# A change to a kernel

A Trainium2 kernel in raw Bass. Each change is traced through the code before it is run; then its result is given, and at the end why.

## The inputs

From the reference program:

~~~python
D_MODEL = 1024
BATCH = 1
SEQ = 1024
DEPTH = 2
GRID_W = 64
CTX_LEN = 256
MIX_WIDTH = D_MODEL
F_GROUPS = 4
F_CH = MIX_WIDTH // 2 // F_GROUPS
F_WIDTH = F_GROUPS * F_CH
H_DIFF = 4
DH = MIX_WIDTH // 2 // H_DIFF // 2
DV = 2 * DH
QK_WIDTH = H_DIFF * 2 * DH
ATT_WIDTH = H_DIFF * DV
F0 = 0
Q0 = F0 + F_WIDTH
K0 = Q0 + QK_WIDTH
V0 = K0 + QK_WIDTH
G0 = V0 + ATT_WIDTH
EVEN_IN = G0 + MIX_WIDTH
CONV_WIDTH = MIX_WIDTH
CONV_K = 3
ODD_IN = 4 * CONV_WIDTH
N_EVEN = (DEPTH + 1) // 2
N_ODD = DEPTH // 2
ROPE_BASE = 10000.0
Q_BLOCK = 128
EPS = 1e-6
ATTN_SCALE = DH ** -0.5
DEPTH_2 = 1
D_RG = D_MODEL
RG_BLOCK_W = 256
RG_BLOCKS = D_RG // RG_BLOCK_W
CONV_W = 4
RG_C = 8.0
HG_EXPAND = 128
HG_HEADS = D_MODEL // HG_EXPAND
HG_DK = HG_EXPAND
HG_DV = D_MODEL // HG_HEADS
HG_CHUNK = 32
F_MIN = 1e-30
D_FF = 4 * D_MODEL
NORM_EPS = 1e-6
SPLIT_SIZES = (D_RG, D_RG, HG_HEADS * HG_DK, HG_HEADS * HG_DK, HG_HEADS * HG_DV, HG_HEADS * HG_DV, D_MODEL, D_MODEL)
def setup_inputs(seed=0):
    out = dict(first_inputs(seed))
    for name, value in second_inputs(seed + 1).items():
        if name != "x":
            out[name + "_2"] = value
    return out
def setup_inputs(seed=0):
    import zlib
    import numpy as np
    out = dict(_drawn_inputs(seed))
    spreads = {}
    factors = {'even_q_norm': 8.0,
     'even_k_norm': 8.0,
     'even_lambda_q1': 8.0,
     'even_lambda_q2': 3.228,
     'even_subln': 6.681,
     'norm_mix_2': 7.257,
     'b_r_2': 45.131,
     'b_i_2': 35.306,
     'hg_norm_2': 24.88,
     'norm_mlp_2': 18.59,
     'norm_final_2': 7.419,
     'conv_b_2': 6.322}
    for name, (base, spread) in spreads.items():
        noise = np.random.default_rng([zlib.crc32(name.encode()), seed]).standard_normal(out[name].shape)
        drawn = base * np.exp(spread * noise) if base else spread * noise
        out[name] = __import__('jax').numpy.asarray(drawn.astype(out[name].dtype))
    for name, factor in factors.items():
        out[name] = (out[name] * factor).astype(out[name].dtype)
    return out
~~~

## The kernel

This version passes the check below. Parts that the changes do not touch are left out, as marked.

~~~python
import concourse.bass as bass
from concourse import mybir
import numpy as np
F32 = mybir.dt.float32
F32R = mybir.dt.float32r
I32 = mybir.dt.int32
ALU = mybir.AluOpType
ACT = mybir.ActivationFunctionType
AX = mybir.AxisListType
P = 128
D = 1024
N = 1024
NC = 256
NK = NC + N
KT = D // P
NT = N // P
GRID_W = 64
GROUPS = 4
HEADS = 4
DH = 64
# ... lines 21 to 82 left out
def build(nc, I, out_dram):
    names = {}
    def sem(name):
        if name not in names:
            names[name] = nc.alloc_semaphore(name)
        return names[name]
# ... lines 89 to 124 left out
    X = at("X", x0, [KT, N])
# ... lines 126 to 152 left out
    qT = at("qT", x0, [HEADS, N])
    kT = at("kT", x0 + 16 * KB, [HEADS, NK])
# ... lines 155 to 166 left out
    kl = at("kl", x0 + 16 * KB, [HEADS, NK], F32R)
    obig = at("obig", x0 + 56 * KB, [32, 2 * DH])
# ... lines 169 to 173 left out
    osq = at("osq", 63 * KB, [2, 2 * DH])
    acol = at("acol", x0 + 82 * KB, [3, 16])
    ocol = at("ocol", x0 + 82 * KB + 256, [96])
    osc = at("osc", t0, [2, 4, P])
    S0, S1, PT, OUT = 0, NK, 2 * NK, 3 * NK
    BLOCKS = HEADS * NT
# ... lines 180 to 182 left out
    def rows_in(b):
        return bank(4, P) if b in (BLOCKS - 3, BLOCKS - 2) else PS[:, OUT:OUT + P]
# ... lines 185 to 214 left out
    PS = nc.alloc_psum_tensor("PS", [P, 4096], F32)
    def acc(s):
        return PS[:, s * 1024:(s + 1) * 1024]
    def bank(b, n=512, off=0):
        return PS[:, b * 512 + off:b * 512 + off + n]
# ... lines 220 to 242 left out
    def sp_program(sp):
# ... lines 244 to 260 left out
        for h in range(2):
            c = slice(h * 512, h * 512 + 512)
            for j in range(4):
                sp.dma_start(X[:, 2 * j:2 * j + 2, c], xk[:, 2 * j:2 * j + 2, c]).then_inc(sem(f"x_loaded{h}{j}"), 16)
# ... lines 265 to 287 left out
                unit_at(base + n, P * (n if n < 8 else n - 6), m)
        for n in range(2):
            unit_at(BASE["eo"] + n, P * n, squares["eo"])
        sp.wait_ge(sem("s0_psum"), 3 * BLOCKS)
        sp.wait_ge(sem("s1_psum"), 3 * BLOCKS)
        for h in range(2):
            c = slice(h * 512, h * 512 + 512)
            sp.dma_start(X[:, :, c], xk[:, :, c]).then_inc(sem("x_back"), 16)
        projection_weights(BASE["eo"], squares["eo"], 2)
        units("oi", 8, [(1024, 128), (2048, 128), (3072, 128), (0, 128)], odd_in)
        projection_weights(BASE["oo"], squares["oo"])
        with sp.Fori(0, 4) as i:
            for j, off in enumerate([0, 128, 1024, 1152, None, None, 6144, 6272]):
                u = i * 8 + (BASE["rg"] + j)
                if off is None:
                    blk = sp.snap(i * 1)
                    m = (w_r, w_i)[j - 4]
                    unit_from(u, j % 2, Wraw[:, j % 2, 0:4, :].rearrange("p (k m) c -> p k (m c)", k=2),
                              m[:, bass.ds(blk, 1), :, :].rearrange("p b k m -> p (b k) m"))
                else:
                    col = sp.snap(i * 256 + off)
                    unit_from(u, j % 2, Wraw[:, j % 2, :, :], w_in2[:, :, bass.ds(col, P)])
        with sp.Fori(0, 4) as i:
            for j in range(10):
                col = sp.snap(i * 256 + ((2048, 3072, 4096, 5120, 7168)[j % 5] + 128 * (j // 5)))
                unit_from(i * 10 + (BASE["hg"] + j), j % 2, Wraw[:, j % 2, :, :], w_in2[:, :, bass.ds(col, P)])
        projection_weights(BASE["ho"], squares["ho"])
        for c in range(4):
            for j in range(8):
                unit_at(BASE["mlp"] + 16 * c + j, c * 1024 + j * P, w_up)
            if c < 3:
                for j in range(8):
                    unit_at(BASE["mlp"] + 16 * c + 8 + j, j * P, w_down[:, c, :, :])
        projection_weights(DOWN, w_down[:, 3, :, :])
        ok = out_dram.rearrange("p (k n) -> p k n", k=KT)
        for h in range(2):
            c = slice(h * 512, h * 512 + 512)
            for j in range(4):
                sp.wait_ge(sem("out_ready"), 8 * h + 2 * j + 2)
                sp.dma_start(ok[:, 2 * j:2 * j + 2, c], X[:, 2 * j:2 * j + 2, c]).then_inc(sem("stored"), 16)
        sp.wait_ge(sem("stored"), 16 * 8)
    def pool_program(pool):
        def split(u, slot, tiles=KT):
            pool.wait_ge(hi_ready, u + 1)
            pool.tensor_tensor(Wlo[:, slot, 0:tiles, :], Wraw[:, slot, 0:tiles, :],
                               Whi[:, slot, 0:tiles, :].bitcast(F32), ALU.subtract).then_inc(lo_ready, 1)
        def splits(a, b):
            with pool.Fori(0, (b - a) // 2) as i:
                for s in range(2):
                    split(i * 2 + (a + s), (a + s) % 2)
        pool.sem_inc(lo_ready, 2)
        splits(0, BASE["eo"])
        split(BASE["eo"], 0)
        pool.wait_ge(sem("gate_read"), 16)
        pool.wait_ge(acc_ready, LAST_GATE + 3)
        def scores_done(b):
            pool.wait_ge(sem("s0_psum"), 3 * (b + 1))
            pool.wait_ge(sem("s1_psum"), 3 * (b + 1))
        def keys_split(h):
            scores_done(h)
            pool.tensor_copy(kh[h][:, :], kT[:, h, :])
            pool.drain()
            pool.tensor_tensor(kl[:, h, :], kT[:, h, :], kh[h][:, :].bitcast(F32), ALU.subtract).then_inc(sem("kl_ready"), 1)
        def block_query(b):
            q = qT[:, b % HEADS, (b // HEADS) * P:(b // HEADS + 1) * P]
            if b >= 6:
                scores_done(b - 2)
# ... lines 355 to 372 stand in the diff
                k = (b - 9) // 2
                if b % 2:
                    pool.tensor_copy(Hh[:, k, :], Y[:, k, :])
                    pool.drain()
                else:
                    pool.tensor_tensor(Bh[:, k, :], Y[:, k, :], Hh[:, k, :].bitcast(F32), ALU.subtract).then_inc(sem("yf_split"), 1)
        splits(BASE["eo"] + 2, BASE["rg"])
        with pool.Fori(0, 4) as i:
            for j in range(8):
                split(i * 8 + (BASE["rg"] + j), j % 2, 4 if j in (4, 5) else KT)
        splits(BASE["hg"], UNITS)
    gate = lambda l: 24 * l + 16
    COPY, IDN, SQRT, SQUARE = ACT.Copy, ACT.Identity, ACT.Sqrt, ACT.Square
    def act_program(act):
        def split(u, slot, load, tiles=KT):
            act.wait_ge(w_loaded[slot], load)
            act.wait_ge(acc_ready, u + 1)
            act.activation(Whi[:, slot, 0:tiles, :], Wraw[:, slot, 0:tiles, :], COPY).then_inc(hi_ready, 1)
        def split_next(i, n, b, tiles=KT):
            b += 1
            if b < UNITS:
                split(i * n + b, b % 2, i * (8 * n) + 16 * (b // 2 + 1), tiles)
        def projection(i, base, shift):
            def square(n):
                evacuated(act, 0, 2, base + n)
                act.wait_ge(sem("sq_added"), 13 * i + (0 if n < 2 else max(n - 2, 1)))
                k, h = (n, 0) if n < 8 else (n - 6, 1)
                if n == 0:
                    act.activation(sacc[:, :, :].rearrange("p h n -> p (h n)"), X[:, 0, :], SQUARE).then_inc(sem("sq_ready"), 1)
                elif n == 1:
                    act.activation(sqs[:, :, :].rearrange("p h n -> p (h n)"), X[:, 1, :], SQUARE).then_inc(sem("sq_ready"), 1)
                else:
                    act.activation(sqs[:, n % 2, :], X[:, k, h * 512:h * 512 + 512], SQUARE).then_inc(sem("sq_ready"), 1)
            def root(h):
                act.wait_ge(sem("ss_psum"), 2 * i + h + 1)
                act.activation(Rn[:, h, :], bank(4 + h), SQRT, bias=EPSC, scale=1.0 / D).then_inc(sem("rms_root"), 1)
            def high(h, k):
                act.wait_ge(sem("tn_ready"), 16 * i + 8 * h + k + 1)
                act.activation(((Bh, Bh, Hh)[i])[:, k, h * 512:h * 512 + 512], tn[:, k % 2, :], IDN, bias=shift(k)).then_inc(sem("norm_hi"), 1)
            for n in range(14):
                split_next(0, 2, base + n + 1)
                square(n)
                if n == 7:
                    root(0)
                if 9 <= n < 13 and i < 3:
                    high(0, 2 * (n - 9))
                    high(0, 2 * (n - 9) + 1)
            root(1)
            if i < 3:
                for k in range(KT):
                    high(1, k)
        act.wait_ge(sem("params_loaded"), 16)
        act.wait_ge(sem("eps_set"), 1)
        act.activation(cs[:, :, 0], P1[:, COL1["c"]:COL1["c"] + 8], ACT.Silu).then_inc(sem("cs_ready"), 1)
        act.activation(cs[:, :, 1], P1[:, COL1["c_ctx"]:COL1["c_ctx"] + 8], ACT.Silu).then_inc(sem("cs_ready"), 1)
        act.wait_ge(sem("lb_shifted"), 1)
        act.activation(small[:, 0:8], small[:, 0:8], ACT.Exp).then_inc(sem("lb_exp"), 1)
        act.wait_ge(sem("lam_abs"), 1)
        act.activation(small[:, 32:40], small[:, 24:32], ACT.Exp, scale=-1.0).then_inc(sem("lam_exp"), 1)
        act.wait_ge(sem("lamsum"), 1)
        act.activation(small[:, 8:10], bank(0, 2), ACT.Exp).then_inc(sem("lamexp"), 1)
        for n in range(2 * KT):
            h, k = n // KT, n % KT
            act.wait_ge(sem(f"x_loaded{h}{k // 2}"), 16)
            if n == 12:
                act.wait_ge(sem("xsq_read"), 1)
            act.activation(xsq[:, n % 12, :], X[:, k, h * 512:h * 512 + 512], SQUARE).then_inc(sem("xsq_ready"), 1)
        split(0, 0, 16)
        for h in range(2):
            act.wait_ge(sem("xsq_read"), 2 * h + 2)
            act.activation(Rx[:, h * 512:h * 512 + 512], bank(4 + h), SQRT, bias=EPSC, scale=1.0 / D).then_inc(sem("x_root"), 1)
        def rows_out(j):
            act.wait_ge(sem("ada_psum"), 2 * j + 2)
            act.activation(mrow[:, :, :], PS[:, 6 * 512:8 * 512].rearrange("p (t n) -> p t n", t=2)[:, :, 0:256], COPY).then_inc(sem("m_copied"), 1)
        def high_half(n):
            k, c = n // 2, slice(n % 2 * 512, n % 2 * 512 + 512)
            act.wait_ge(sem("x_tn"), n + 1)
            act.activation(Hh[:, k, c], tnx[:, n % 4, :], IDN, bias=M[:, k, 0:1]).then_inc(sem("x_hi"), 1)
# ... lines 451 to 461 left out
        for k in range(KT):
# ... lines 463 to 466 left out
            act.activation(xsq[:, 4 + k % 4, 0:NC], Xc[:, k, :], SQUARE).then_inc(sem("csq_ready"), 1)
        act.wait_ge(sem("x_lo"), 2 * KT)
        act.dma_start(rope[:, :, :], nW["rope"].rearrange("p (a n) -> p a n", a=2)).then_inc(sem("rope_loaded"), 16)
        def context_root():
            act.wait_ge(sem("csq_read"), KT)
            act.activation(Rc[:, :], bank(6, NC), SQRT, bias=EPSC, scale=1.0 / D).then_inc(sem("c_root"), 1)
            act.dma_start(tok[:, :, :, :, :].rearrange("p h c a n -> p (h c a n)"), nW["token_dft"]).then_inc(sem("tok_loaded"), 16)
        def context_modulate():
            for k in range(KT):
# ... lines 476 to 478 left out
                act.activation(tnc[:, k % 2, :], Xc[:, k, :], IDN, scale=A0c[:, k:k + 1], bias=M[:, k, 1:2])
# ... lines 480 to 493 left out
        def qk_square(c):
# ... lines 495 to 497 left out
            act.activation(qsq[:, 0:N], acc(u % 2), SQUARE)
            if c >= 4:
                act.activation(qsq[:, N:NK], bank(6, NC), SQUARE)
# ... lines 501 to 505 left out
            act.activation((qraw if c < 4 else kraw)[:, c % 2, 0:N], acc(u % 2), COPY).then_inc(acc_free[u % 2], 1)
        def qk_root(c):
            act.wait_ge(sem("qssq"), c + 1)
            act.wait_ge(sem("qR_free"), c + 1)
            act.activation(qR[:, 0:N], bank(4, N), SQRT, bias=EPSC, scale=1.0 / DH)
            if c >= 4:
                act.activation(qR[:, N:NK], bank(7, NC), SQRT, bias=EPSC, scale=1.0 / DH)
            act.drain().then_inc(sem("qroot"), 1)
        def v_copy(c):
            u = BASE["v"] + c
            split_next(0, 2, u)
            got(act, 0, 2, u)
            if c:
                act.wait_ge(sem("v_psum"), c)
            act.activation(qsq[:, 0:N], acc(u % 2), COPY)
            act.activation(qsq[:, N:NK], bank(6, NC), COPY)
            act.drain().then_inc(acc_free[u % 2], 1)
        split_next(0, 2, 1)
        uf_out(0)
        uf_out(1)
        context_root()
        split_next(0, 2, 2)
        fold_copy(0)
        context_modulate()
        uf_out(2)
        split_next(0, 2, 3)
        fold_copy(1)
        fourier_out(0)
        uf_out(3)
        fold_copy(2)
        fourier_out(1)
        qk_square(0)
        fold_copy(3)
        fourier_out(2)
        qk_root(0)
        qk_square(1)
        fourier_out(3)
        for c in range(1, 7):
            qk_root(c)
            qk_square(c + 1)
        qk_root(7)
        for c in range(4):
            v_copy(c)
        act.wait_ge(sem("v_psum"), 4)
        act.wait_ge(sem("qR_free"), 9)
        with act.Fori(0, 2) as i:
            for s in range(2):
                split_next(i, 2, BASE["g"] + s)
                got(act, i, 2, BASE["g"] + s)
                act.wait_ge(sem("sg_free"), i * 2 + (s + 1))
                act.activation((qsq, qR)[s][:, 0:N], acc(s), ACT.Silu).then_inc(acc_free[s], 1)
        for u in range(BASE["g"] + 4, LAST_GATE):
            split_next(0, 2, u)
            got(act, 0, 2, u)
            act.activation(Y[:, u - BASE["g"], :], acc(u % 2), ACT.Silu).then_inc(acc_free[u % 2], 1)
        split_next(0, 2, LAST_GATE)
        def exps(b):
            for m in range(2):
                act.wait_ge(sem("negmax"), 2 * b + m + 1)
                if b >= 4 and m:
                    act.wait_ge(sem("weights_ready"), b - 1)
                act.activation(weights_of(b, m)[:, :], PS[:, (S0, S1)[m]:(S0, S1)[m] + NK], ACT.Exp,
                               bias=acol[:, b % 3, 5 + m:6 + m], accum_out=acol[:, b % 3, 7 + m:8 + m]).then_inc(sem("exp_ready"), 1)
        def weights_out(b):
            act.wait_ge(sem("pt_psum"), b + 1)
            if b:
                act.wait_ge(sem("o_psum"), b if b < BLOCKS - 2 else b - 1)
# ... lines 573 to 579 stand in the diff
                act.activation(Y[:, 7, :], bank(5, N), COPY).then_inc(acc_free[1], 1)
            if c == 3:
                split_next(0, 2, BASE["eo"])
            if c >= 4:
                output_out(c - 4)
            if c >= 3:
# ... lines 586 to 592 stand in the diff
            hd, c = n % HEADS, slice(n // HEADS * 512, n // HEADS * 512 + 512)
            act.wait_ge(sem("y_raw"), n + 1)
            act.activation(Hh[:, 4 + hd, c], Y[:, 4 + hd, c], COPY).then_inc(sem("y_hi"), 1)
        weights_out(29)
        output_out(28)
        act.drain()
        act.activation(Y[:, 7, :], Y[:, 7, :], ACT.Silu).then_inc(sem("g7_ready"), 1)
        weights_out(30)
        output_root(0)
        output_out(29)
        weights_out(31)
        output_out(30)
        y_high(0)
        y_high(1)
        output_out(31)
        y_high(2)
        output_root(1)
        for n in range(3, 8):
            y_high(n)
        projection(0, BASE["eo"], lambda k: M[:, 24 + k, 0:1])
        for i in range(8):
            b = BASE["oi"] + 4 * i
            if i:
                split_next(0, 2, b)
                act.wait_ge(acc_free[1], (b - 1) // 2 + 2)
                act.activation(Hh[:, i - 1, :], cv[:, :], COPY).then_inc(sem("yo_hi"), 1)
            got(act, 0, 2, b)
            split_next(0, 2, b + 1)
            act.wait_ge(sem("cgs_free"), i + 1)
            act.activation(cgs[:, :], acc(0), COPY).then_inc(acc_free[0], 1)
            split_next(0, 2, b + 2)
            got(act, 0, 2, b + 2)
            act.wait_ge(sem("osg_free"), i + 1)
            act.activation(sg[:, :], acc(0), ACT.Silu).then_inc(acc_free[0], 1)
            split_next(0, 2, b + 3)
        split_next(0, 2, BASE["oo"])
        evacuated(act, 0, 2, BASE["oo"] - 1)
        act.activation(Hh[:, 7, :], cv[:, :], COPY).then_inc(sem("yo_hi"), 1)
        projection(1, BASE["oo"], lambda k: ZERO[:, 0:1])
        for i in range(4):
            b = BASE["rg"] + 8 * i
            for m in range(2):
                if i and m == 0:
                    split_next(0, 2, b)
                got(act, 0, 2, b + m)
                split_next(0, 2, b + m + 1)
                act.wait_ge(sem("xp_free"), i * 2 + (m + 1))
                act.activation(xp[:, 3:3 + N], acc(m), COPY).then_inc(acc_free[m], 1)
                act.wait_ge(sem("xc_ready"), i * 2 + (m + 1))
                act.activation(xch[:, m, :], xc[:, m, :], COPY).then_inc(sem("xch_ready"), 1)
            for m in range(2):
                if m:
                    split_next(0, 2, b + 3, 4)
                got(act, 0, 2, b + 2 + m)
                act.wait_ge(sem("scan_done"), i * 2 + (m + 1))
                act.activation(gel[:, m, :], acc(m), ACT.Gelu_apprx_tanh).then_inc(acc_free[m], 1)
            split_next(0, 2, b + 4, 4)
            got(act, 0, 2, b + 4)
            act.activation(ra[:, 1, :], bank(4, N), ACT.Sigmoid, bias=P2[:, i * 2 + COL2["b_r_2"] + 1:i * 2 + COL2["b_r_2"] + 2]).then_inc(sem("rg_psum_read"), 1)
            act.activation(ra[:, 0, :], acc(0), ACT.Sigmoid, bias=P2[:, i * 2 + COL2["b_r_2"]:i * 2 + COL2["b_r_2"] + 1]).then_inc(acc_free[0], 1)
            split_next(0, 2, b + 5)
            got(act, 0, 2, b + 5)
            act.activation(Yr[:, i * 2 + 1, :], bank(6, N), ACT.Sigmoid, bias=P2[:, i * 2 + COL2["b_i_2"] + 1:i * 2 + COL2["b_i_2"] + 2]).then_inc(sem("rg_psum_read"), 1)
            act.activation(Yr[:, i * 2, :], acc(1), ACT.Sigmoid, bias=P2[:, i * 2 + COL2["b_i_2"]:i * 2 + COL2["b_i_2"] + 1]).then_inc(acc_free[1], 1)
            split_next(0, 2, b + 6)
            for m in range(2):
                act.drain()
                act.wait_ge(sem("ru_free"), i * 2 + (m + 1))
                act.activation(ru[:, :], ra[:, m, :], ACT.Tanh, scale=NSPL[:, i * 2 + m:i * 2 + m + 1])
                act.drain()
                act.activation(ra[:, m, :], ra[:, m, :], ACT.Exp, scale=SPL[:, i * 2 + m:i * 2 + m + 1]).then_inc(sem("a_ready"), 1)
# ... lines 664 to 673 left out
        def head_norm(h):
            act.wait_ge(sem("ho_psum"), h + 1)
            act.wait_ge(sem("gm_ready"), h + 1)
            act.activation(hg[:, :], bank(6, N), SQUARE).then_inc(sem("hosq"), 1)
            act.wait_ge(sem("hossq"), h + 1)
            act.activation(hroot, hss, SQRT, bias=EPSC, scale=1.0 / P).then_inc(sem("horoot"), 1)
# ... lines 680 to 687 left out
        def f_out(h):
# ... lines 689 to 697 left out
            act.activation(hk[:, :], acc(u % 2), ACT.Sigmoid, scale=-1.0).then_inc(acc_free[u % 2], 1)
# ... lines 699 to 754 left out
    def dve_program(dve):
        stt, tt, ts = dve.scalar_tensor_tensor, dve.tensor_tensor, dve.tensor_scalar
        def projection(i, base, add_to, gain, shift):
            H, L = ((Bh, Bl), (Bh, Bl), (Hh, Hl), (None, None))[i]
            def residual(n):
                u = base + n
                got(dve, 0, 2, u)
                if n < 2:
                    add_to(X[:, n, :], acc(u % 2), n).then_inc(acc_free[u % 2], 1)
                else:
                    k, h = (n, 0) if n < 8 else (n - 6, 1)
                    add_to(X[:, k, h * 512:h * 512 + 512], acc(u % 2)[:, 0:512], k).then_inc(acc_free[u % 2], 1)
            def add_square(n):
                dve.wait_ge(sem("sq_ready"), 14 * i + n + 1)
                if n == 1:
                    tt(sacc[:, :, :], sacc[:, :, :], sqs[:, :, :], ALU.add).then_inc(sem("sq_added"), 1)
                else:
                    h = 0 if n < 8 else 1
                    tt(sacc[:, h, :], sacc[:, h, :], sqs[:, n % 2, :], ALU.add).then_inc(sem("sq_added"), 1)
# ... lines 774 to 778 left out
            def scaled(h, k):
                c = slice(h * 512, h * 512 + 512)
                if i == 3:
                    stt(X[:, k, c], X[:, k, c], gain(k), Rn[:, h, :], ALU.mult, ALU.mult).then_inc(sem("out_ready"), 1)
                else:
                    stt(tn[:, k % 2, :], X[:, k, c], gain(k), Rn[:, h, :], ALU.mult, ALU.mult).then_inc(sem("tn_ready"), 1)
            def low(h, k):
                dve.wait_ge(sem("norm_hi"), 16 * i + 8 * h + k + 1)
                c = slice(h * 512, h * 512 + 512)
                stt(L[:, k, c], tn[:, k % 2, :], shift(k), H[:, k, c].bitcast(F32), ALU.add, ALU.subtract).then_inc(sem("norm_lo"), 1)
# ... lines 789 to 837 left out
        def modulation_columns(j):
            dve.wait_ge(sem("m_psum"), j + 1)
            ps = bank(4 + j % 2, 8).rearrange("p (a b) -> p a b", b=2)
            tt(M[:, 2 * j:2 * j + 2, :], ps[:, 0:2, :], bias_of(2 * j, 2), ALU.add)
            tt(M[:, 8 + 2 * j:10 + 2 * j, :], ps[:, 2:4, :], bias_of(8 + 2 * j, 2), ALU.add)
            dve.drain()
            g = P1[:, COL1["norm_g"] + 2 * j:COL1["norm_g"] + 2 * j + 2]
            stt(A0c[:, 2 * j:2 * j + 2], M[:, 8 + 2 * j:10 + 2 * j, 1], 1.0, g, ALU.add, ALU.mult)
            stt(A0[:, 2 * j:2 * j + 2], M[:, 8 + 2 * j:10 + 2 * j, 0], 1.0, g, ALU.add, ALU.mult)
            dve.drain().then_inc(sem("m_ready"), 1)
        def scaled_half(n):
            k, c = n // 2, slice(n % 2 * 512, n % 2 * 512 + 512)
            stt(tnx[:, n % 4, :], X[:, k, c], A0[:, k:k + 1], Rx[:, c], ALU.mult, ALU.mult).then_inc(sem("x_tn"), 1)
        def low_half(n):
            k, c = n // 2, slice(n % 2 * 512, n % 2 * 512 + 512)
            dve.wait_ge(sem("x_hi"), n + 1)
            stt(Hl[:, k, c], tnx[:, n % 4, :], M[:, k, 0:1], Hh[:, k, c].bitcast(F32), ALU.add, ALU.subtract).then_inc(sem("x_lo"), 1)
        def add_fours(n):
            a = 4 * (n % 3)
            for b in (0, 2):
                dve.wait_ge(sem("xsq_ready"), 4 * n + b + 2)
                tt(xsq[:, a + b, :], xsq[:, a + b, :], xsq[:, a + b + 1, :], ALU.add)
            dve.drain()
            tt(xsq[:, a, :], xsq[:, a, :], xsq[:, a + 2, :], ALU.add).then_inc(sem("xsq_added"), 1)
# ... lines 862 to 880 left out
        ts(w, z, 2.0, None, ALU.add)
# ... lines 882 to 889 left out
        for q in (15, 13, 11, 9, 7, 5, 3):
            dve.drain()
            stt(pz, pz, 1.0 / q, s2, ALU.add, ALU.mult)
        dve.drain()
        stt(pz, pz, 1.0, w, ALU.add, ALU.mult)
# ... lines 895 to 897 left out
        stt(pz, pz, 2.0, w, ALU.mult, ALU.add)
# ... lines 899 to 911 left out
        ts(OMLB, LB, -1.0, 1.0, ALU.mult, ALU.add)
# ... lines 913 to 917 left out
        ts(NLAM, NLAM, -LAM_INIT, None, ALU.add)
# ... lines 919 to 921 left out
        dve.drain()
        for k in range(KT):
            tt(Xc[:, k, :], Xc[:, k, :], Rc[:, :], ALU.mult).then_inc(sem("c_scaled"), 1)
        for g in range(GROUPS):
            lo = bank(4, N).rearrange("p (a h c n) -> p a h c n", a=2, h=2, c=2)
            Z = Zf[:, g % 2, :, :, :, :]
            dve.wait_ge(sem("chan_psum"), g + 1)
            dve.wait_ge(sem("hi_copied"), g + 1)
            tt(fa[:, :, :, :, :], lo, Z[:, 0:2, :, :, :], ALU.add)
            tt(fb[:, :, :, :, :], lo, Z[:, 0:2, :, :, :], ALU.subtract)
            dve.drain().then_inc(sem("fold_done"), 1)
            tt(Z[:, 0, :, :, :], fa[:, 0, :, :, :], fa[:, 1, :, :, :], ALU.add)
            tt(Z[:, 2, :, :, :], fa[:, 0, :, :, :], fa[:, 1, :, :, :], ALU.subtract)
            tt(Z[:, 1, :, 0, :], fb[:, 0, :, 0, :], fb[:, 1, :, 1, :], ALU.subtract)
            tt(Z[:, 1, :, 1, :], fb[:, 0, :, 1, :], fb[:, 1, :, 0, :], ALU.add)
            tt(Z[:, 3, :, 0, :], fb[:, 0, :, 0, :], fb[:, 1, :, 1, :], ALU.add)
            tt(Z[:, 3, :, 1, :], fb[:, 0, :, 1, :], fb[:, 1, :, 0, :], ALU.subtract)
            dve.drain().then_inc(sem("fold_ready"), 1)
            for k in range(KT if g == 0 else 0):
                dve.wait_ge(sem("c_hi"), k + 1)
                tt(Hcl[:, k, :], tnc[:, k % 2, :], Hch[:, k, :].bitcast(F32), ALU.subtract).then_inc(sem("c_lo"), 1)
        dve.wait_ge(sem("chan_psum"), GROUPS)
        dve.memset(vrow[:, :], 0.0).then_inc(sem("vrow_cleared"), 1)
        dve.wait_ge(sem("rope_loaded"), 16)
        for c in range(8):
            ph, n, dst, off = ("q", N, qT, 0) if c < 4 else ("k", NK, kT, NC)
            g = QG if ph == "q" else P1[:, COL1["even_k_norm"]:COL1["even_k_norm"] + 1]
            s, hd = c % 2, c % 4
            dve.wait_ge(sem("qroot"), c + 1)
            dve.wait_ge(acc_free[s], (BASE[ph] + hd) // 2 + 2)
            dve.reciprocal(qR[:, 0:n], qR[:, 0:n])
            dve.drain()
            stt(qz[:, :], (qraw if ph == "q" else kraw)[:, s, 0:N], g, qR[:, 0:N], ALU.mult, ALU.mult)
            if ph == "k":
                stt(kT[:, hd, 0:NC], kraw[:, s, N:NK], g, qR[:, N:NK], ALU.mult, ALU.mult)
            dve.drain().then_inc(sem("qR_free"), 1)
            dve.stream_shuffle(qzs[:, :], qz[:, :], SWAP16)
            dve.drain()
            tt(qz[:, :], qz[:, :], rope[:, 0, :], ALU.mult)
            tt(qzs[:, :], qzs[:, :], rope[:, 1, :], ALU.mult)
            dve.drain()
            tt(dst[:, hd, off:off + N], qz[:, :], qzs[:, :], ALU.add)
            dve.drain()
        with dve.Fori(0, 2) as i:
            for s in range(2):
                h = dve.snap(i * 256 + s * 128)
                dve.wait_ge(sem("v_psum"), i * 2 + (s + 1))
                dve.tensor_copy(vT[:, 2:10, bass.ds(h, P)], bank(4, N).rearrange("p (t v) -> p t v", v=P))
                dve.tensor_copy(vT[:, 0:2, bass.ds(h, P)], bank(7, 2 * P).rearrange("p (t v) -> p t v", v=P))
                dve.drain().then_inc(sem("v_out"), 1)
        def gate_row(t):
            dve.wait_ge(sem("gate_psum"), t + 1)
            dve.tensor_copy(vrow[:, :], bank(4 + t % 2, 256)).then_inc(sem("gate_copied"), 1)
        def gate_column(t):
            dve.wait_ge(sem("gate_turned"), t + 1)
            tt(M[:, 16 + 2 * t:18 + 2 * t, :], bank(6 + t % 2, 4).rearrange("p (a b) -> p a b", b=2), bias_of(16 + 2 * t, 2), ALU.add).then_inc(sem("gate_done"), 1)
        products_after = {0: 0, 3: 1, 5: 2, 8: 3}
        for t in range(16):
            if t:
                gate_column(t - 1)
            gate_row(t)
            if t in products_after:
                u = products_after[t]
                evacuated(dve, 0, 2, BASE["g"] + u)
                tt(Y[:, u, :], Y[:, u, :], (qsq, qR)[u % 2][:, 0:N], ALU.mult).then_inc(sem("sg_free"), 1)
        gate_column(15)
        dve.drain()
# ... lines 989 to 1002 stand in the diff
        def combine(b):
            s = b % 3
            dve.wait_ge(sem("exp_ready"), 2 * b + 2)
            if b >= 3:
                dve.wait_ge(sem("o_ready"), b - 2)
            dve.reciprocal(acol[:, s, 9:11], acol[:, s, 7:9])
            dve.drain()
# ... lines 1010 to 1025 stand in the diff
            dve.drain()
        def rows_scaled(n):
            h, hd = n // HEADS, n % HEADS
            if n >= 2:
                dve.wait_ge(sem("oT_psum"), n - 1)
            tt(osc[:, n % 2, :, :], obig[:, 16 * h:16 * h + 16, :].rearrange("p (t a) v -> p t a v", a=HEADS)[:, :, hd, :],
               ocol[:, 64 + 16 * h:80 + 16 * h].rearrange("p (t a) -> p t a", a=HEADS)[:, :, hd:hd + 1].to_broadcast([P, 4, P]),
               ALU.mult).then_inc(sem("osc_ready"), 1)
        def y_of(n):
            return Y[:, 4 + n % HEADS, n // HEADS * 512:n // HEADS * 512 + 512]
        def gated_rows(n):
            dve.wait_ge(sem("oT_psum"), n + 1)
            stt(y_of(n), bank((5, 6, 4)[n % 3]), SUBG, y_of(n), ALU.mult, ALU.mult).then_inc(sem("y_raw"), 1)
        def rows_low(n):
            dve.wait_ge(sem("y_hi"), n + 1)
            hd, c = n % HEADS, slice(n // HEADS * 512, n // HEADS * 512 + 512)
            tt(Hl[:, 4 + hd, c], y_of(n), Hh[:, 4 + hd, c].bitcast(F32), ALU.subtract).then_inc(sem("y_lo"), 1)
# ... lines 1043 to 1057 stand in the diff
        rows_low(1)
        rows_inverse(1)
        rows_scaled(4)
        rows_scaled(5)
        rows_low(2)
        rows_low(3)
        gated_rows(4)
        rows_scaled(6)
        gated_rows(5)
        rows_scaled(7)
        gated_rows(6)
        gated_rows(7)
        for n in range(4, 8):
            rows_low(n)
        dve.wait_ge(sem("x_back"), 32)
        def gated(layer):
            return lambda x, ps, k: stt(x, ps, M[:, gate(layer) + k, 0:1], x, ALU.mult, ALU.add)
        def plain(x, ps, k):
            return tt(x, x, ps, ALU.add)
        projection(0, BASE["eo"], gated(0), lambda k: A1[:, k:k + 1], lambda k: M[:, 24 + k, 0:1])
        dve.memset(up[:, :], 0.0)
        cw = COL1["odd_conv_w"]
        dve.drain()
        for i in range(8):
            b = BASE["oi"] + 4 * i
            w = [P1[:, cw + 8 * t + i:cw + 8 * t + i + 1] for t in range(3)]
            evacuated(dve, 0, 2, b)
            got(dve, 0, 2, b + 1)
            tt(up[:, 1:1 + N], acc(1), cgs[:, :], ALU.mult).then_inc(acc_free[1], 1)
            dve.drain().then_inc(sem("cgs_free"), 1)
            ts(cv[:, :], up[:, 0:N], w[0], None, ALU.mult)
            dve.drain()
            stt(cv[:, :], up[:, 1:1 + N], w[1], cv[:, :], ALU.mult, ALU.add)
            dve.drain()
            stt(cv[:, :], up[:, 2:2 + N], w[2], cv[:, :], ALU.mult, ALU.add)
            dve.drain()
            evacuated(dve, 0, 2, b + 2)
            tt(cv[:, :], cv[:, :], sg[:, :], ALU.mult)
            dve.drain().then_inc(sem("osg_free"), 1)
            got(dve, 0, 2, b + 3)
            tt(cv[:, :], cv[:, :], acc(1), ALU.mult).then_inc(acc_free[1], 1)
            dve.wait_ge(sem("yo_hi"), i + 1)
            dve.drain()
            tt(Hl[:, i, :], cv[:, :], Hh[:, i, :].bitcast(F32), ALU.subtract).then_inc(sem("yo_lo"), 1)
            dve.drain()
        projection(1, BASE["oo"], gated(1), lambda k: P1[:, COL1["norm_mix_2"] + k:COL1["norm_mix_2"] + k + 1], lambda k: ZERO[:, 0:1])
        dve.memset(xp[:, :], 0.0)
        dve.drain().then_inc(sem("xp_free"), 1)
        for i in range(4):
            b = BASE["rg"] + 8 * i
            for m in range(2):
                w = [P2[:, i * 2 + COL2["conv_w_2"] + 8 * t + m:i * 2 + COL2["conv_w_2"] + 8 * t + m + 1] for t in range(4)]
                cb = P2[:, i * 2 + COL2["conv_b_2"] + m:i * 2 + COL2["conv_b_2"] + m + 1]
                evacuated(dve, 0, 2, b + m)
                ts(xc[:, m, :], xp[:, 3:3 + N], w[3], cb, ALU.mult, ALU.add)
                for t in (2, 1, 0):
                    dve.drain()
                    ins = stt(xc[:, m, :], xp[:, t:t + N], w[t], xc[:, m, :], ALU.mult, ALU.add)
                ins.then_inc(sem("xc_ready"), 1)
                if m == 0:
                    dve.drain().then_inc(sem("xp_free"), 1)
                dve.wait_ge(sem("xch_ready"), i * 2 + (m + 1))
                tt(xcl[:, m, :], xc[:, m, :], xch[:, m, :].bitcast(F32), ALU.subtract).then_inc(sem("xcl_ready"), 1)
            for m in range(2):
                dve.drain()
                evacuated(dve, 0, 2, b + 5)
                yf = Yr[:, i * 2 + m, :]
# ... lines 1125 to 1129 left out
                stt(tmp, tmp, 1.0, ru[:, :], ALU.add, ALU.mult).then_inc(sem("w_ready"), 1)
# ... lines 1131 to 1133 left out
                dve.tensor_tensor_scan(tmp, ra[:, m, :], yf, 0.0, ALU.mult, ALU.add)
# ... lines 1135 to 1165 left out
        def states(h):
            dve.wait_ge(sem("kv_psum"), h + 1)
            for c in range(1, 8):
# ... lines 1169 to 1171 left out
                else:
                    stt(hS[:, c - 1, :], hS[:, c - 2, :], hdec[:, c - 1:c], kv, ALU.mult, ALU.add)
                dve.drain()
            dve.drain().then_inc(sem("states_ready"), 1)
        def row_sums(h):
            dve.wait_ge(sem("hosq"), h + 1)
            dve.tensor_reduce(hss, hg[:, :].rearrange("p (c v) -> p c v", v=P), AX.X, ALU.add).then_inc(sem("hossq"), 1)
# ... lines 1179 to 1184 left out
        def mix_in(h):
# ... lines 1186 to 1189 left out
            tt(Yr[:, h, :], Yr[:, h, :], hm[:, :], ALU.add)
# ... lines 1191 to 1198 left out
        for h in range(HG_HEADS):
# ... lines 1200 to 1206 left out
            ts(hF[:, :], hF[:, :], omlb, lb, ALU.mult, ALU.add)
# ... lines 1208 to 1261 left out
        for c in range(4):
# ... lines 1263 to 1270 left out
            for k in range(8 if c < 3 else 0):
                u = BASE["mlp"] + 16 * c + 8 + k
                got(dve, 0, 2, u)
                tt(X[:, k, :], X[:, k, :], acc(k % 2), ALU.add).then_inc(acc_free[k % 2], 1)
            dve.drain()
        projection(3, DOWN, plain, lambda k: P2[:, COL2["norm_final_2"] + k:COL2["norm_final_2"] + k + 1], None)
    def pe_program(pe):
# ... lines 1278 to 1483 left out
            pe.wait_ge(sem("ctx_free"), c + 1)
            context(BASE["k"] + c).then_inc(acc_ready, 1)
        for c in range(4):
            half(BASE["v"] + c, 0)
            if c == 0:
                qk_sum(7)
            else:
                if c == 1:
                    pe.wait_ge(sem("qroot"), 8)
                v_turn(c - 1)
            half(BASE["v"] + c, 1)
            if c == 0:
                pe.wait_ge(sem("ctx_free"), 5)
            context(BASE["v"] + c).then_inc(acc_ready, 1)
        half(BASE["g"], 0)
        v_turn(3)
        half(BASE["g"], 1).then_inc(acc_ready, 1)
        def gate_tiles(t):
            pe.wait_ge(sem(f"gate_loaded{t % 2}"), 16 * (t // 2 + 1))
            if t >= 2:
                pe.wait_ge(sem("gate_copied"), t - 1)
            column_tiles(bank(4 + t % 2, 256), adaV[t % 2], "gate_psum")
            pe.drain().then_inc(sem("gate_read"), 1)
        def gate_turn(t):
            pe.wait_ge(sem("gate_copied"), t + 1)
            if t >= 2:
                pe.wait_ge(sem("gate_done"), t - 1)
            for a in range(2):
                ins = mm(bank(6 + t % 2, 2, 2 * a), vrow[:, a * P:(a + 1) * P], pick[:, :], start=True, stop=True)
            ins.then_inc(sem("gate_turned"), 1)
        pe.wait_ge(sem("v_out"), 5)
        pe.wait_ge(sem("vrow_cleared"), 1)
        for t in range(2):
            mm(bank(4 + t, 256), ident, vrow[:, :], start=True, stop=True)
        gate_tiles(0)
        turns = [(0,), (1, 2), (3,), (4,), (5, 6), (7,), (8,), (9, 10), (11,), (12,), (13,), (14,)]
        for n in range(12):
            u = BASE["g"] + 1 + n // 2
            last = half(u, n % 2)
            if n % 2:
                last.then_inc(acc_ready, 1)
            for t in turns[n]:
                gate_turn(t)
                gate_tiles(t + 1)
        def late_gate(h):
            if h == 0:
                pe.wait_ge(lo_ready, LAST_GATE + 3)
                pe.wait_ge(sem("gate_done"), 15)
            c = slice(h * 512, h * 512 + 512)
            for k in range(KT):
                last = triple(LAST_GATE, k, bank(5 + h), (Hh, Hl), c)
            if h:
                last.then_inc(acc_ready, 1)
        def scores(b):
            s, h = b % 2, b % HEADS
            if b == 0:
                evacuated(pe, 0, 2, LAST_GATE - 2)
                evacuated(pe, 0, 2, LAST_GATE - 1)
            if b < HEADS:
                terms = ((qT[:, h, 0:P], kT[:, h, :]),)
            else:
                terms = ((qh[:, s, :], kh[h][:, :]), (ql[:, s, :], kh[h][:, :]), (qh[:, s, :], kl[:, h, :]))
                pe.wait_ge(sem("ql_ready"), b - HEADS + 1)
                pe.wait_ge(sem("kl_ready"), min(b - HEADS + 1, HEADS))
            if b:
                pe.wait_ge(sem("exp_ready"), 2 * b)
            end = len(terms) - 1
            for i, (k1, w1, k0, w0) in enumerate(((0, 256, 0, 512), (256, 512, 512, 512), (768, 512, 1024, 256))):
# ... lines 1552 to 1558 stand in the diff
        def turn(b):
            pe.wait_ge(sem("weights_ready"), b + 1)
            if b == 0:
                evacuated(pe, 0, 2, LAST_GATE)
            if b:
                pe.wait_ge(sem("pt_ready"), b)
            if 2 <= b < BLOCKS - 1:
                pe.wait_ge(sem("o_ready"), b - 1)
            for t in range(10):
                ins = pe.transpose(PS[:, PT + t * P:PT + (t + 1) * P], weights_of(b, 0)[:, t * P:(t + 1) * P], ident)
            ins.then_inc(sem("pt_psum"), 1)
        def output(b):
            h = b % HEADS
            pe.wait_ge(sem("pt_ready"), b + 1)
            if b == BLOCKS - 2:
                pe.wait_ge(sem("o_ready"), b)
            for t in range(10):
                ins = mm(rows_in(b), probT[:, b % 2, t, :], vT[:, t, h * P:(h + 1) * P], start=(t == 0), stop=(t == 9))
            ins.then_inc(sem("o_psum"), 1)
        def rows_turn(n):
            pe.wait_ge(sem("osc_ready"), n + 1)
            if n == 0:
                pe.wait_ge(sem("pt_ready"), BLOCKS)
            if n == 2:
                pe.wait_ge(sem("o_ready"), BLOCKS - 1)
            if n >= 3:
                pe.wait_ge(sem("y_raw"), n - 2)
            for t in range(4):
                ins = pe.transpose(bank((5, 6, 4)[n % 3], P, t * P), osc[:, n % 2, t, :], ident)
            ins.then_inc(sem("oT_psum"), 1)
        for c in range(BLOCKS):
            scores(c)
            if c == 0:
                gate_turn(15)
            if c < 2:
                late_gate(c)
            if c >= 2:
                turn(c - 2)
            if c >= 3:
                output(c - 3)
        def even_wait(h, k):
            if k < 4:
                pe.wait_ge(sem("yf_split"), k + 1)
                pe.wait_ge(sem("exp_ready"), 2 * BLOCKS)
            else:
                pe.wait_ge(sem("y_lo"), 4 * h + k - 3)
        e0, A, B = BASE["eo"], range(4), range(4, 8)
        even = (Hh, Hl, Bh)
        quad(e0, A, even, even_wait, (0,))
        turn(30)
        output(29)
        turn(31)
        output(30)
        rows_turn(0)
        rows_turn(1)
        output(31)
        rows_turn(2)
        rows_turn(3)
        quad(e0, A, even, even_wait, (1,))
        quad(e0 + 1, A, even, even_wait, (0,))
        rows_turn(4)
        rows_turn(5)
        quad(e0 + 1, A, even, even_wait, (1,))
        rows_turn(6)
        rows_turn(7)
        quad(e0, B, even, even_wait, (0,))
        quad(e0 + 1, B, even, even_wait, (0,))
# ... lines 1626 to 1817 left out
~~~

## The check

Each version is built for the chip and then run in the instruction-level simulator with its race detector on. The run must end, and the outputs must be finite and agree with the reference within bounds. A version can fail by a data race, a semaphore race, a deadlock, NaN or inf, wrong values, a read of memory that it has not written, or a refusal by the build. The simulator fills memory that was never written with NaN and refuses most reads of bytes that still belong to an earlier tile.

## Change 1, to the kernel above

~~~diff
--- before.py
+++ after.py
@@ -355,18 +355,10 @@
             pool.tensor_copy(qh[:, b % 2, :], q)
             pool.drain()
             pool.tensor_tensor(ql[:, b % 2, :], q, qh[:, b % 2, :].bitcast(F32), ALU.subtract).then_inc(sem("ql_ready"), 1)
-        def block_square(b):
-            pool.wait_ge(sem("o_ready"), b + 1)
-            if b >= 2:
-                pool.wait_ge(sem("o_summed"), b - 1)
-            pool.tensor_tensor(osq[:, b % 2, :], obig[:, b, :], obig[:, b, :], ALU.mult).then_inc(sem("osq_ready"), 1)
-        for b in range(HEADS, BLOCKS + 5):
+        for b in range(HEADS, BLOCKS):
             if b < 2 * HEADS:
                 keys_split(b - HEADS)
-            if b < BLOCKS:
-                block_query(b)
-            if b >= 5:
-                block_square(b - 5)
+            block_query(b)
             if b == 8:
                 split(BASE["eo"] + 1, 1)
             if 9 <= b < 17:
@@ -573,7 +565,9 @@
             act.activation(probT[:, b % 2, :, :].rearrange("p t n -> p (t n)"), PS[:, PT:PT + NK], COPY).then_inc(sem("pt_ready"), 1)
         def output_out(b):
             act.wait_ge(sem("o_psum"), b + 1)
-            act.activation(obig[:, b, :], rows_in(b), IDN, scale=acol[:, b % 3, 9:10]).then_inc(sem("o_ready"), 1)
+            act.activation(obig[:, b, :], rows_in(b), IDN, scale=acol[:, b % 3, 9:10])
+            act.activation(osq[:, b % 2, :], rows_in(b), SQUARE, scale=acol[:, b % 3, 9:10],
+                           accum_out=ocol[:, b:b + 1]).then_inc(sem("o_ready"), 1)
         for c in range(BLOCKS):
             if c == 2:
                 got(act, 0, 2, LAST_GATE)
@@ -586,7 +580,7 @@
                 weights_out(c - 3)
             exps(c)
         def output_root(h):
-            act.wait_ge(sem("o_summed"), 16 * h + 16)
+            act.drain()
             act.activation(ocol[:, 32 + 16 * h:48 + 16 * h], ocol[:, 16 * h:16 * h + 16], SQRT, bias=EPSC,
                            scale=1.0 / (2 * DH)).then_inc(sem("oroot"), 1)
         def y_high(n):
@@ -989,14 +983,14 @@
         stt(A1, M[:, 32:40, 0], 1.0, P1[:, COL1["norm_g"] + 8:COL1["norm_g"] + 16], ALU.add, ALU.mult)
         def shifts(b):
             s = b % 3
-            for i in range(2):
+            dve.wait_ge(sem("s1_psum"), 3 * b + 1)
+            dve.reduce_max(acol[:, s, 3:4], PS[:, S1:S1 + 256], AX.X).then_inc(sem("shared_read"), 1)
+            for i in range(3):
                 dve.wait_ge(sem("s0_psum"), 3 * b + i + 1)
-                dve.reduce_max(acol[:, s, i:i + 1], bank(i), AX.X)
-            dve.wait_ge(sem("s0_psum"), 3 * b + 3)
+                dve.reduce_max(acol[:, s, i:i + 1], bank(i, 512 if i < 2 else 256), AX.X)
+            dve.drain()
+            dve.tensor_reduce(acol[:, s, 5:6], acol[:, s, 0:3], AX.X, ALU.max, negate=True).then_inc(sem("negmax"), 1)
             dve.wait_ge(sem("s1_psum"), 3 * b + 3)
-            dve.reduce_max(acol[:, s, 2:4], bank(2).rearrange("p (m n) -> p m n", m=2), AX.X)
-            dve.drain()
-            dve.tensor_reduce(acol[:, s, 5:6], acol[:, s, 0:3], AX.X, ALU.max, negate=True).then_inc(sem("negmax"), 1)
             dve.reduce_max(acol[:, s, 4:5], bank(3, N), AX.X)
             dve.drain()
             dve.tensor_reduce(acol[:, s, 6:7], acol[:, s, 3:5], AX.X, ALU.max, negate=True).then_inc(sem("negmax"), 1)
@@ -1010,16 +1004,11 @@
             stt(acol[:, s, 11:12], acol[:, s, 7:8], acol[:, s, 10:11], NLAM, ALU.mult, ALU.mult)
             dve.drain()
             stt(weights_of(b, 0)[:, :], weights_of(b, 1)[:, :], acol[:, s, 11:12], weights_of(b, 0)[:, :], ALU.mult, ALU.add).then_inc(sem("weights_ready"), 1)
-        def block_sum(b):
-            dve.wait_ge(sem("osq_ready"), b + 1)
-            dve.tensor_reduce(ocol[:, b:b + 1], osq[:, b % 2, :], AX.X, ALU.add).then_inc(sem("o_summed"), 1)
         for c in range(BLOCKS + 1):
             if c < BLOCKS:
                 shifts(c)
             if c >= 1:
                 combine(c - 1)
-            if c >= 6:
-                block_sum(c - 6)
         def rows_inverse(h):
             dve.wait_ge(sem("oroot"), h + 1)
             dve.reciprocal(ocol[:, 64 + 16 * h:80 + 16 * h], ocol[:, 32 + 16 * h:48 + 16 * h])
@@ -1043,15 +1032,11 @@
         rows_inverse(0)
         rows_scaled(0)
         rows_scaled(1)
-        for b in (27, 28, 29):
-            block_sum(b)
         gated_rows(0)
         rows_scaled(2)
         gated_rows(1)
         rows_scaled(3)
-        block_sum(30)
         gated_rows(2)
-        block_sum(31)
         dve.wait_ge(sem("g7_ready"), 1)
         gated_rows(3)
         rows_low(0)
@@ -1552,7 +1537,7 @@
                 for n, (q, k) in enumerate(terms):
                     one = mm(PS[:, S1 + k1:S1 + k1 + w1], q[64:128], k[64:128, k1:k1 + w1], start=(n == 0), stop=(n == end))
                     if i == 2 and n == 0:
-                        pe.wait_ge(sem("s1_psum"), 3 * b + 1)
+                        pe.wait_ge(sem("shared_read"), b + 1)
                     zero = mm(PS[:, S0 + k0:S0 + k0 + w0], q[0:64], k[0:64, k0:k0 + w0], start=(n == 0), stop=(n == end))
                 one.then_inc(sem("s1_psum"), 1)
                 zero.then_inc(sem("s0_psum"), 1)
~~~

### Trace

**Step 1. Hunks in order.**
- Pool: `block_square` goes, with its waits on `o_ready` and `o_summed`, its write of `osq` and its increment of `osq_ready`. The loop now ends at BLOCKS (32) instead of BLOCKS + 5.
- ScalarE `output_out`: the write of `obig` loses its increment. A second activation squares `rows_in(b)` into `osq[:, b % 2]`, accumulates into `ocol[:, b]` and increments `o_ready`.
- ScalarE `output_root`: the wait on `o_summed` becomes `act.drain()`.
- VectorE `shifts`: it first waits for `s1_psum` 3b+1, reads `PS[:, S1:S1+256]` into `acol` column 3 and increments the new `shared_read`. Columns 0 to 2 come from banks 0, 1 and the lower half of bank 2, and column 4 from banks 3 and 4.
- VectorE: `block_sum` and its three groups of calls go.
- TensorE `scores`: the wait before the third `zero` product changes from `s1_psum` 3b+1 to `shared_read` b+1.

**Step 2. Pool without `block_square`.** Does a remaining Pool write lose an order it needs? `block_query(b)` keeps `scores_done(b - 2)` for b >= 6. At b=6 it reuses slot 0 of `qh`/`ql`, last read by scores(4), and it waits for 3*5=15 on both score semaphores. At b=31 it reuses slot 1 after scores(29). The `Y` to `Hh`/`Bh` work for b=9 to 16 follows `scores_done(7)` and later, and Pool waited earlier for `LAST_GATE + 3`, so the late gate's reads of `Hh` are over. The addresses of `Bh` are left out, so nothing is claimed about an alias. The query slots close on `scores_done`.

**Step 3. The two activations in `output_out`.** Are the operands legal, and is the sum right? ScalarE may read PSUM; the output is SBUF; the scale is a per-partition column. With function(scale*x), the second gives (x/sum)^2 and its sum, which is the value `block_sum` formed. `exps` already uses `accum_out` on an uncleared column. `osq` is 2*128*4 = 1024 bytes and now has no reader. Its slots are written by one engine alone.

**Step 4. `o_ready` on the second activation.** TensorE `turn(b)` and `output(b)` may overwrite bank 7 after `o_ready`, and `combine(b)` may overwrite `acol` column 9. Both activations read them, but only the second signals. The Trainium skill's PSUM page calls the ScalarE queue strict FIFO, but it does not state in so many words that an earlier activation's completion is covered by a later one's increment. For `obig` the question closes separately: `output_root` begins with `act.drain()`, and VectorE reads `obig` only after `oroot`. For the bank-7 read a small doubt about the detector remains.

**Step 5. `ocol` into the root.** output_root(0) reads columns 0 to 15. By then output_out(0) to output_out(28) are issued and `act.drain()` stands between. output_root(1) follows output_out(31) and also drains. No stale read.

**Step 6. Banks in the new `shifts`.** S0 covers columns 0 to 1279 and S1 covers 1280 to 2559. Bank 2 is columns 1024 to 1535: S0 keys 1024 to 1279, then S1 keys 0 to 255. The first `one` product (k1=0, w1=256) writes the upper half. VectorE reads it after `s1_psum` 3b+1. The third `zero` writes the lower half only after `shared_read` b+1, so there is no collision, and the two row tiles do not meet in that bank. Its `start` clears bits of the bank, but the S1 part is complete. Then `bank(2, 256)` is read after `s0_psum` 3b+3. ScalarE reads banks 0 to 2 for m=0 while VectorE reads banks 3 and 4: different banks.

**Step 7. Columns of `acol`.** Columns 0 to 2 and column 3 are written, a drain follows, and column 5 is reduced from 0:3. Column 4 is written, a drain follows, and column 6 is reduced from 3:5. All five maxima are present, with 256 + 1024 = 1280 keys for S1 and 512 + 512 + 256 for S0.

**Step 8. The new TensorE wait, middle trip.** At b=10 TensorE has passed `exp_ready` 20 and stops before the third `zero` for `shared_read` 11. VectorE reaches shifts(10) after combine(8), which needs `exp_ready` 18 and `o_ready` 6, that is output_out(5). ScalarE does that at c=9, on `o_psum` 6 from output(5), issued by TensorE at c=8. All of that precedes scores(10), so the middle closes. At b=31, combine(29) needs `o_ready` 27, output_out(26), fed by output(26) at c=29. That closes too.

**Step 9. The first trip, b=0.** What must VectorE pass before shifts(0)? Its program order is: the loop `for t in range(16)` with `gate_column(t - 1)` and `gate_row(t)`, then `gate_column(15)`, `dve.drain()`, the `stt(A1, ...)`, and then the loop that calls `shifts(c)`. `gate_column(15)` begins with `dve.wait_ge(sem("gate_turned"), t + 1)`, so it waits for 16.

Who raises `gate_turned` to 16? `gate_turn(t)` adds one per call. The list `turns` holds (0,), (1, 2), (3,), (4,), (5, 6), (7,), (8,), (9, 10), (11,), (12,), (13,), (14,): fifteen calls, 0 to 14, so the count is 15. The sixteenth is in the block loop:

`scores(c)` then `if c == 0: gate_turn(15)`.

So gate_turn(15) stands behind scores(0) on the TensorE queue.

**Step 10. Running scores(0).** For b=0 `terms` has one entry, so end=0 and n takes only 0. i=0 issues `one` and `zero`, giving `s1_psum`=1 and `s0_psum`=1. i=1 gives 2 and 2. i=2 issues `one` into bank 4, then with `i == 2 and n == 0` reaches `pe.wait_ge(sem("shared_read"), b + 1)`, that is 1. The only printed increment of `shared_read` is in `shifts`, and the name is new with this change. VectorE can reach it only after `gate_turned` 16, and TensorE can give that only after this wait.

The former wait, `s1_psum` 3b+1 = 1, was met by TensorE's own first product, so the old order had no such dependence on VectorE.

**Step 11. Could anything else release it?** gate_row(15) needs `gate_psum` 16, supplied by `gate_tiles(15)` after gate_turn(14), so VectorE does arrive at gate_column(15). ScalarE in exps(0) waits for `negmax` 1, also from shifts(0). Pool's `keys_split(0)` waits in `scores_done(0)` for 3 on `s0_psum`, which stays at 2. SP waits for later counts. None of them increments `shared_read` or `gate_turned`. The cycle holds on every schedule.

**Step 12. Weighing.** The doubt in Step 4 concerns output_out(0), long after scores(0), so it cannot be met first. The arithmetic, banks and columns close. The forecast is a deadlock in the first block: TensorE in scores(0) waiting for `shared_read` 1, VectorE in gate_column(15) waiting for `gate_turned` 16.

Verdict before the run: it deadlocks (chance of passing: 2 in 100).

### Result

The version deadlocked.

~~~text
DeadlockException: Deadlock detected!
simulate(): machine quiescent with 22 timeline(s) still parked — deadlock:
  core 0 I-1383: parked on SemWait { wait: SyncWait { sync_type: semaphore, id: 172, ant_name: Some("negmax"), wait_mode: sem_ge_imm, wait_value: Some(1), wait_reg: None }, receive_overhead_ns: 8 }
  core 0 I-263: parked on SemWait { wait: SyncWait { sync_type: semaphore, id: 128, ant_name: Some("s0_psum"), wait_mode: sem_ge_imm, wait_value: Some(96), wait_reg: None }, receive_overhead_ns: 0 }
  core 0 I-3761: parked on SemWait { wait: SyncWait { sync_type: semaphore, id: 231, ant_name: Some("gate_turned"), wait_mode: sem_ge_imm, wait_value: Some(16), wait_reg: None }, receive_overhead_ns: 7 }
[cut]
~~~

## Trying a fix

Steps 9 and 10 found this: VectorE's `gate_turned` 16 is I-3761, ScalarE's `negmax` 1 is I-1383, and SP's `s0_psum` 96 is I-263. TensorE's `shared_read` line is in the cut part. The repair must issue `gate_turn(15)` before `scores(0)`.

~~~diff
--- before.py
+++ after.py
@@ -1573,7 +1573,7 @@
             ins.then_inc(sem("oT_psum"), 1)
         for c in range(BLOCKS):
-            scores(c)
             if c == 0:
                 gate_turn(15)
+            scores(c)
             if c < 2:
                 late_gate(c)
~~~

`gate_turn(15)` needs `gate_copied` 16 and `gate_done` 14, which VectorE supplies without any score. It writes bank 7, while `scores(0)` writes banks 0 to 4. VectorE then passes `gate_column(15)` and raises `shared_read`. No count changes. The remaining risk is the unsignalled first activation in `output_out`: the detector may not accept the second one's `o_ready` as covering its bank-7 read. Unprinted aliases of `osq` add a little doubt. Chance of passing: 80 in 100.

The patched version passed the check.

The pass confirms that nothing `gate_turn(15)` needs lies behind `scores(0)`, and no race was reported for `output_out`; the patched version was not run on a chip. The patch cures the cycle and keeps the whole change. It gives up the overlap of `scores(0)` with the wait for `gate_copied` 16. "Must issue `gate_turn(15)` before `scores(0)`" is too strong: any place after `gate_tiles(15)` and before the first `shared_read` wait breaks the cycle. TensorE's own line is not among the printed messages; that it is parked on `shared_read` 1 follows from the code, and the pass of the patch agrees with it.

## Why change 1 failed

The deciding rule, from the code: a wait holds everything behind it in its engine's program. Before the change, `s1_psum` 3b+1 was met by TensorE's own first product, so the order of `scores(0)` and `gate_turn(15)` did no harm. The Trainium skill's page on debugging hangs names unsatisfiable semaphore waits as a cause of hangs, so a chip would hang too (not run).

The trace in hindsight. The forecast was right, and Steps 9 and 10 decided it. The middle trips of Step 8 hold on a recount. One statement in Step 11 is false: Pool does not get as far as `keys_split(0)`. It stops earlier, at `pool.wait_ge(acc_ready, LAST_GATE + 3)`, whose last increment likely comes from `late_gate(1)`, issued at c == 1; the starting count of `acc_ready` is in left-out lines. Pool still raises neither semaphore of the cycle, so the forecast is unaffected. Step 4 left a doubt about the first activation's read of bank 7. The patched version keeps that code and passed, so the checker does not object to it; the pass settles nothing about a chip. Step 2 left the address of `Bh` open because those lines are left out, and the pass shows no checker fault there.

To carry over. When a change makes an engine wait for another engine's increment, list what the other engine must pass before that increment, on the first trip as well as later ones, and check that none of it depends on work issued behind the new wait.
